# A change to a kernel

A Trainium2 kernel in raw Bass. Each change is traced through the code before it is run; then its result is given, and at the end why.

## The inputs

From the reference program:

~~~python
D_MODEL = 1024
BATCH = 1
SEQ = 1024
DEPTH = 1
CHUNK = 64
Q_BLOCK = 128
A_HEADS = 8
A_HEAD_DIM = 64
B_Q_HEADS = 16
B_KV_HEADS = 2
B_GROUP = B_Q_HEADS // B_KV_HEADS
B_HEAD_DIM = 64
WINDOW = 128
WINDOW_CHUNKS = WINDOW // CHUNK
NUM_BUCKETS = 32
MAX_DISTANCE = 128
TOTAL_HEADS = A_HEADS + B_Q_HEADS
D_FF = 4 * D_MODEL
DEEPNORM_ALPHA = (2 * DEPTH) ** 0.25
DEEPNORM_BETA = (8 * DEPTH) ** -0.25
LN_EPS = 1e-5
NEG_INF = -1e30
A_QK_WIDTH = A_HEADS * 2 * A_HEAD_DIM
A_V_WIDTH = A_HEADS * 2 * A_HEAD_DIM
B_Q_WIDTH = B_Q_HEADS * B_HEAD_DIM
B_KV_WIDTH = B_KV_HEADS * B_HEAD_DIM
IN_WIDTH = 2 * A_QK_WIDTH + A_V_WIDTH + B_Q_WIDTH + 2 * B_KV_WIDTH + 2 * D_MODEL
kernel_name = 'hybrid_diffattn_swa_sink_gated_deepnorm'
_drawn_inputs = setup_inputs
def setup_inputs(seed: int = 0) -> dict:
    key = jax.random.key(seed)
    ks = jax.random.split(key, 24)
    nrm = jax.random.normal
    f_in = D_MODEL ** -0.5
    col_scale = jnp.concatenate([
        jnp.ones((2 * A_QK_WIDTH,)), jnp.full((A_V_WIDTH,), DEEPNORM_BETA),
        jnp.ones((B_Q_WIDTH + B_KV_WIDTH,)), jnp.full((B_KV_WIDTH,), DEEPNORM_BETA),
        jnp.ones((2 * D_MODEL,))]) * f_in
    return {
        'x': nrm(ks[0], (BATCH, SEQ, D_MODEL)),
        'ln_in_g': 1.0 + 0.02 * nrm(ks[1], (D_MODEL,)),
        'ln_in_b': 0.02 * nrm(ks[2], (D_MODEL,)),
        'rel_bias': 0.5 * nrm(ks[3], (NUM_BUCKETS, TOTAL_HEADS)),
        'w_in': nrm(ks[4], (DEPTH, D_MODEL, IN_WIDTH)) * col_scale,
        'lambda_q1': 0.1 * nrm(ks[5], (DEPTH, A_HEAD_DIM)),
        'lambda_k1': 0.1 * nrm(ks[6], (DEPTH, A_HEAD_DIM)),
        'lambda_q2': 0.1 * nrm(ks[7], (DEPTH, A_HEAD_DIM)),
        'lambda_k2': 0.1 * nrm(ks[8], (DEPTH, A_HEAD_DIM)),
        'subln_g': 1.0 + 0.02 * nrm(ks[9], (DEPTH, 2 * A_HEAD_DIM)),
        'sinks': 0.5 * nrm(ks[10], (DEPTH, B_Q_HEADS)),
        'w_branch_a': nrm(ks[11], (DEPTH, A_V_WIDTH, D_MODEL)) * (DEEPNORM_BETA * A_V_WIDTH ** -0.5),
        'w_branch_b': nrm(ks[12], (DEPTH, B_Q_WIDTH, D_MODEL)) * (DEEPNORM_BETA * B_Q_WIDTH ** -0.5),
        'w_out': nrm(ks[13], (DEPTH, D_MODEL, D_MODEL)) * (DEEPNORM_BETA * f_in),
        'ln1_g': 1.0 + 0.02 * nrm(ks[14], (DEPTH, D_MODEL)),
        'ln1_b': 0.02 * nrm(ks[15], (DEPTH, D_MODEL)),
        'w_ff1': nrm(ks[16], (DEPTH, D_MODEL, D_FF)) * (DEEPNORM_BETA * f_in),
        'w_ff2': nrm(ks[17], (DEPTH, D_FF, D_MODEL)) * (DEEPNORM_BETA * D_FF ** -0.5),
        'ln2_g': 1.0 + 0.02 * nrm(ks[18], (DEPTH, D_MODEL)),
        'ln2_b': 0.02 * nrm(ks[19], (DEPTH, D_MODEL)),
    }
def setup_inputs(seed=0):
    import zlib
    import numpy as np
    out = dict(_drawn_inputs(seed))
    spreads = {}
    factors = {'lambda_q1': 200.0,
     'lambda_k1': 5.041,
     'lambda_q2': 7.362,
     'lambda_k2': 8.0,
     'subln_g': 26.971,
     'sinks': 200.0,
     'w_branch_b': 14.882,
     'ln1_g': 7.881,
     'ln1_b': 7.885,
     'ln2_g': 24.738,
     'ln2_b': 24.024}
    for name, (base, spread) in spreads.items():
        noise = np.random.default_rng([zlib.crc32(name.encode()), seed]).standard_normal(out[name].shape)
        drawn = base * np.exp(spread * noise) if base else spread * noise
        out[name] = __import__('jax').numpy.asarray(drawn.astype(out[name].dtype))
    for name, factor in factors.items():
        out[name] = (out[name] * factor).astype(out[name].dtype)
    return out
~~~

## The kernel

This version passes the check below. Parts that the changes do not touch are left out, as marked.

~~~python
import math
from contextlib import ExitStack
import numpy as np
import concourse.bass as bass
from concourse import mybir
F32 = mybir.dt.float32
F32R = mybir.dt.float32r
ALU = mybir.AluOpType
ACT = mybir.ActivationFunctionType
P = 128
SEQ = 1024
DM = 1024
KT = DM // P
NT = SEQ // P
HALF = 512
# ... lines 16 to 21 left out
D_FF = 4 * DM
FF_STEPS = D_FF // (2 * P)
ALPHA = 2.0 ** 0.25
# ... lines 25 to 30 left out
Q_A, K_A, V_A, Q_B, K_B, V_B, G_A, G_B = 0, 1024, 2048, 3072, 4096, 4224, 4352, 5376
TILES = ([(k, h) for h in range(A_HEADS) for k in ("qa", "ka", "va")]
# ... lines 33 to 35 left out
TILE = {t: n for n, t in enumerate(TILES)}
FF0 = TILE[("ff", 0)]
# ... lines 38 to 55 left out
MLP_FREED = freed(False, 2 * FF0 - 1)
BATCHES = []
for _h in range(A_HEADS):
    for _i in range(NT):
        if _i > 0:
            BATCHES += [("pa", _h, _i - 1, b) for b in range(1 + (_i - 1) // 4)]
        elif _h > 0:
# ... lines 63 to 67 left out
BATCHES += [("pb", s, b) for s in range(B_STEPS) for b in range(2 if s % NT else 1)]
BATCHES += [(kind, t, b) for kind in ("ya", "h1") for t in range(NT) for b in range(2)]
BATCH = {b: n for n, b in enumerate(BATCHES)}
SCORES = [("a", h, i, m, c) for h in range(A_HEADS) for i in range(NT) for c in range(1 + i // 4) for m in range(2)]
# ... lines 72 to 77 stand in the diff
    o_spill = nc.dram_tensor("o_spill", (SEQ, DM), F32, kind="Internal").ap()
    mix_spill = nc.dram_tensor("mix_spill", (KT, P, SEQ), F32, kind="Internal").ap()
    bias_line = nc.dram_tensor("bias_line", (A_HEADS + B_HEADS, LINE), F32, kind="Internal").ap()
    bias_rows = nc.dram_tensor("bias_rows", (A_HEADS + B_HEADS, P, LINE), F32, kind="Internal").ap()
    with ExitStack() as ctx:
        def sb(name, shape, dt=F32):
            return ctx.enter_context(nc.sbuf_tensor(name, shape, dt))
        def sem(name):
            return ctx.enter_context(nc.semaphore(name))
        y_at = -(-nc.sbuf_base // 32) * 32
        y = [sb("y_hi", [P, KT, SEQ], F32R), sb("y_lo", [P, KT, SEQ], F32R)]
        aux = [nc.alloc_sbuf_tensor_at(f"aux{i}", [P, 2, SEQ], F32, offset=y_at + (i * KT + 6) * SEQ * 4) for i in range(2)]
        hT = [sb("hT_hi", [P, KT, SEQ], F32R), sb("hT_lo", [P, KT, SEQ], F32R)]
        p_more = nc.alloc_sbuf_tensor_at("p_more", [P, 2, SEQ], F32R, offset=y_at + 4 * KT * SEQ * 4)
        res = sb("res", [P, NT, DM])
        mix = sb("mix", [P, 4, SEQ])
        w_raw = sb("w_raw", [P, KT, P])
        w = [sb("w_hi", [P, 2, KT, P], F32R), sb("w_lo", [P, 2, KT, P], F32R)]
        o_buf = sb("o_buf", [P, DM])
        bias_b_buf = sb("bias_b_buf", [P, DM])
# ... lines 98 to 109 left out
        s_b = mix[:, 0:2, :].rearrange("p s k -> p (s k)")[:, 0:1568].rearrange("p (s c k) -> p s c k", s=2, c=4)
        p_b = mix[:, 2:4, 0:768]
        o_sum = o_buf[:, 0:512].rearrange("p (s e) -> p s e", s=2)
        o_rows = o_buf[:, 512:1024].rearrange("p (s e) -> p s e", s=4)
        s_a = mix[:, 0:4, :].rearrange("p (s m) k -> p s m k", m=2)
# ... lines 115 to 117 left out
        ln_mid = [mix[:, 0, :], mix[:, 1, :]]
        line_sb = mix[0:A_HEADS + B_HEADS, 2, 0:LINE]
        gb_rows = mix[0:2 * KT, 2, HALF:HALF + P]
        gb_cols = small[:, 224:224 + 2 * KT]
        h_full = mix[:, 0:2, :].rearrange("p s (j q) -> p (s j) q", j=2)
        onehot = mix[0:BUCKETS, 3, 0:LINE]
# ... lines 124 to 133 stand in the diff
        lam_e = small[:, 4:8]
        sink = small[:, 8:24]
        mean_var = small[:, 240:248]
        rstd = small[:, 252:256]
# ... lines 138 to 143 left out
        neg_mean = small[:, 248:252]
        sink_b, neg_sink = (small[:, 160 + 16 * n:176 + 16 * n].rearrange("p (g c) -> p g c", c=4) for n in range(2))
        mx4, neg_max4, sums4, inv4 = (small[:, 192 + 8 * n:200 + 8 * n].rearrange("p (s c) -> p s c", s=2) for n in range(4))
        sq_sum = small[:, 72:136].rearrange("p (t h) -> p t h", h=A_HEADS)
        std = small[:, 256:260]
# ... lines 149 to 154 stand in the diff
        gb_turned = sem("gb_turned")
        h_turned = sem("h_turned")
        h_hi = sem("h_hi")
        h_full_done = sem("h_full_done")
# ... lines 159 to 164 left out
        raw_loaded = sem("raw_loaded")
        w_hi_done = sem("w_hi_done")
        w_lo_done = sem("w_lo_done")
        gemm_done = sem("gemm_done")
        freed_act = sem("freed_act")
        freed_dve = sem("freed_dve")
# ... lines 171 to 173 left out
        tr_lo = sem("tr_lo")
# ... lines 175 to 193 left out
        ln_centred = sem("ln_centred")
        ln_gain = sem("ln_gain")
        ln_done = sem("ln_done")
# ... lines 197 to 211 left out
        res_loaded = [sem(f"res_loaded{t}") for t in range(NT)]
        wo_loaded = [sem(f"wo_loaded{t}") for t in range(KT)]
        wo_hi = sem("wo_hi")
        wo_lo = [sem("wo_lo_pool"), sem("wo_lo_dve")]
# ... lines 216 to 225 stand in the diff
        lam_dve = sem("lam_dve")
        eps_ready = sem("eps_ready")
        dve_chain = sem("dve_chain")
        stored = sem("stored")
        y_norm = sem("y_norm")
        sq_done = sem("sq_done")
        mean_ready = sem("mean_ready")
        block = ctx.enter_context(nc.Block())
# ... lines 234 to 236 left out
        def w_source(kind, n):
            cols = {"qa": Q_A, "ka": K_A, "va": V_A, "kb": K_B, "vb": V_B, "ga": G_A, "gb": G_B}
            if kind == "qb":
                src = w_in[0].rearrange("(t p) c -> p t c", p=P)
                return [(w_raw[:, :, g * HD:(g + 1) * HD],
                         src[:, :, Q_B + (n + 8 * g) * HD:Q_B + (n + 8 * g + 1) * HD]) for g in range(2)]
            if kind == "mb":
                return [(w_raw[g * HD:(g + 1) * HD, :, :],
                         w_branch_b[0, g * HALF:(g + 1) * HALF, n * P:(n + 1) * P].rearrange("(t p) c -> p t c", p=HD))
                        for g in range(2)]
            if kind in cols:
                src = w_in[0, :, cols[kind] + n * P:cols[kind] + (n + 1) * P]
            elif kind == "ma":
                src = w_branch_a[0, :, n * P:(n + 1) * P]
            else:
                src = w_ff1[0, :, n * P:(n + 1) * P]
            src = src.rearrange("(t p) c -> p t c", p=P)
            return [(w_raw[:, g * 4:g * 4 + 4, :], src[:, g * 4:g * 4 + 4, :]) for g in range(2)]
        def row(a):
# ... lines 256 to 294 left out
        def _(sp):
# ... lines 296 to 342 left out
            for n in range(2, FF0):
# ... lines 344 to 361 left out
                if n >= 3 and TILES[n - 3][0] == "mb":
# ... lines 363 to 368 left out
                    sp.dma_start(res[:, c, :], o_spill[c * P:(c + 1) * P, :]).then_inc(o_loaded[c], 16)
                if kind == "ga" and i >= 4:
                    sp.wait_ge(mix_stored[i - 4], 32)
                    sp.dma_start(mix[:, i - 4, :], mix_spill[i - 4]).then_inc(mix_loaded[i - 4], 16)
                if n >= 3 and TILES[n - 3][0] == "ma" and TILES[n - 3][1] < 4:
                    c = TILES[n - 3][1]
                    sp.wait_ge(mixed, 2 * (c + 1))
                    sp.dma_start(mix[:, c, :], mix_spill[c + 4]).then_inc(mix_loaded[c], 16)
                if kind == "ma" and i == 0:
                    sp.wait_ge(scores_read, SCORE[("b", B_STEPS // NT - 1, NT - 1, 1, 0)] + 1)
                    constants(ln_in_loaded, (ln_in[0], row(ln_in_g)), (ln_in[1], row(ln_in_b)))
                if kind == "ma" and i == KT - 1:
                    load_weights(n + 1)
                    for t in range(NT):
# ... lines 383 to 386 left out
                        sp.dma_start(mix[:, t % 4, :], w_out[0, t * P:(t + 1) * P, :]).then_inc(wo_loaded[t], 16)
# ... lines 388 to 391 left out
                    for n in (4, 5):
                        sp.wait_ge(*wo_split(n))
                    sp.dma_start(ln_mid[0], row(ln1_g)).then_inc(late_loaded, 16)
# ... lines 395 to 424 stand in the diff
            for c in range(4):
                sp.wait_ge(mix_stored[c], 32)
        @block.tensor
        def _(pe):
            def three(bank, lhs, rhs, start, stop):
                pe.matmul(bank, lhs[0], rhs[0], start=start, stop=False)
                pe.matmul(bank, lhs[0], rhs[1], start=False, stop=False)
                return pe.matmul(bank, lhs[1], rhs[0], start=False, stop=stop)
            def group(n, half, kts=range(KT)):
                g = POS[(n, half)]
                if kts[0] == 0:
                    pe.wait_ge(w_lo_done, n + 1)
                    if g >= 2:
                        act = TILES[ORDER[g - 2][0]][0] in FREED_BY_ACT
                        pe.wait_ge(freed_act if act else freed_dve, freed(act, g - 2))
                right = y if TILES[n][0] in ("ma", "mb") else hT
                for t in kts:
                    mm = three(GEMM[g % 2][:, :], [a[:, n % 2, t, :] for a in w],
                               [a[:, t, half * HALF:(half + 1) * HALF] for a in right], t == 0, t == KT - 1)
                if kts[-1] == KT - 1:
                    mm.then_inc(gemm_done, 1)
            def transposes(batch):
                n = BATCH[batch]
                if n >= 2:
                    pe.wait_ge(tr_lo, n - 1)
                for at, src in probs_tiles(batch):
                    mm = pe.transpose(TR[n % 2][:, at * P:(at + 1) * P], src, ident[:, :])
                mm.then_inc(tr_done, 1)
            def scores(units, k_slot, pieces):
                if units[1] >= 3:
                    pe.wait_ge(scores_read, units[1] - 2)
                for queries, keys, at in pieces:
                    for left, right in ((0, 0), (0, 1), (1, 0)):
                        for m in range(2):
                            rows = slice(m * HD, (m + 1) * HD)
                            mm = pe.matmul(SC[units[m] % 3][:, at:at + keys.stop - keys.start], queries[left][rows],
# ... lines 461 to 597 left out
            for n in range(KT):
                pe.wait_ge(merged_lo, 2 * n + 2)
                pe.wait_ge(*wo_split(n))
                for g in range(4):
                    t, half = g // 2, g % 2
                    mm = three(RING[g][:, :], [a[:, n, t * P:(t + 1) * P] for a in hT],
                               [a[:, n, half * HALF:(half + 1) * HALF] for a in y], n == 0, n == KT - 1)
                    if n == KT - 1:
                        mm.then_inc(ring_done, 1)
            def h1_transposed(t):
                pe.wait_ge(ln_done, NT + t + 1)
                for b in range(2):
                    transposes(("h1", t, b))
            ring = 4
            for t in range(2, NT):
                for half in range(2):
                    pe.wait_ge(ring_read, ring - 3)
                    for n in range(KT):
                        mm = three(RING[ring % 4][:, :], [a[:, n, t * P:(t + 1) * P] for a in hT],
                                   [a[:, n, half * HALF:(half + 1) * HALF] for a in y], n == 0, n == KT - 1)
                    mm.then_inc(ring_done, 1)
                    ring += 1
# ... lines 620 to 661 stand in the diff
            def split_weights(upto):
                while splits[0] <= min(upto, len(TILES) - 1):
                    n = splits[0]
                    act.wait_ge(raw_loaded, 32 * (n + 1))
                    if n >= 2:
                        act.wait_ge(gemm_done, LAST[n - 2] + 1)
                    act.activation(w[0][:, n % 2], w_raw[:, :, :], ACT.Copy).then_inc(w_hi_done, 1)
                    splits[0] += 1
            def batch_hi(batch, scale=1.0):
                act.wait_ge(tr_done, BATCH[batch] + 1)
                for dst, src in batch_views(batch, 0):
                    ins = act.activation(dst, src, ACT.Copy, scale=scale)
                ins.then_inc(tr_hi, 1)
            def group_hi(n, half):
                kind, h = TILES[n]
                g = POS[(n, half)]
                act.wait_ge(gemm_done, g + 1)
                cols = slice(half * HALF, (half + 1) * HALF)
                src = GEMM[g % 2][:, :]
                if kind == "qa":
                    act.activation(q[0][:, h % 2, cols], src, ACT.Copy, scale=SCALE).then_inc(qk_hi, 1)
                elif kind == "qb":
                    act.activation(q_b[0][:, half, h % 2, :], src, ACT.Copy, scale=SCALE).then_inc(qk_hi, 1)
                elif kind in ("ka", "kb"):
                    act.activation(k[0][:, h % 2, cols], src, ACT.Copy).then_inc(qk_hi, 1)
                elif kind in ("va", "vb"):
                    act.activation(vT[:, cols], src, ACT.Copy).then_inc(freed_act, 1)
                else:
                    act.activation(res[:, h, cols], src, ACT.Sigmoid).then_inc(freed_act, 1)
            def deviation(n):
                act.wait_ge(var_ready, n + 1)
                act.activation(std[:, n % 4:n % 4 + 1], mean_var[:, 2 * (n % 4) + 1:2 * (n % 4) + 2], ACT.Sqrt, bias=eps).then_inc(std_done, 1)
            def normed(t):
                s = t % 4
                act.wait_ge(rstd_ready, t + 1)
                act.activation(res[:, t, :], res[:, t, :], ACT.Identity, bias=neg_mean[:, s:s + 1], scale=rstd[:, s:s + 1]).then_inc(ln_done, 1)
            def tokens_hi(n):
                act.wait_ge(h_full_done, n + 1)
                act.activation(hT[0][:, n % KT, n // KT * HALF:(n // KT + 1) * HALF], h_full[:, n % 4, :], ACT.Copy).then_inc(h_hi, 1)
# ... lines 701 to 709 stand in the diff
            for t in range(4):
                deviation(t)
                if t:
                    normed(t - 1)
            normed(3)
            split_weights(0)
            for n in range(KT):
# ... lines 717 to 721 left out
                if n == 3:
                    act.wait_ge(line_done, 1)
                    act.activation(line_sb, SC[0][0:A_HEADS + B_HEADS, 0:LINE], ACT.Copy).then_inc(line_sb_done, 1)
# ... lines 725 to 744 left out
            def out_rows(n, h, i):
# ... lines 746 to 752 left out
                act.activation(unused[:, :], o_sum[:, n % 2, 0:P], ACT.Square, scale=inv[:, i % 4, 0:1],
                               accum_out=sq_sum[:, i, h:h + 1]).then_inc(sq_done, 1)
# ... lines 755 to 843 left out
            for kind in ("b", "a"):
                for c in range(KT):
# ... lines 846 to 856 left out
                    if kind == "a":
                        act.wait_ge(tr_lo, BATCH[("ya", c, 1)] + 1)
# ... lines 859 to 863 left out
                if kind == "b":
                    act.wait_ge(sq_done, A_HEADS * NT)
                    act.activation(sq_sum[:, :, :], sq_sum[:, :, :], ACT.Sqrt, bias=eps, scale=1.0 / P).then_inc(y_norm, 1)
                for c in range(KT):
                    split_weights(TILE[("m" + kind, c)] + 1)
                    if kind == "a":
                        for half in range(2):
                            if c == KT - 1 and half:
                                act.wait_ge(gemm_done, 2 * TILE[("ma", KT - 1)] + 2)
                                out_hi(0)
                            act.wait_ge(mixed, 2 * c + half + 1)
                            cols = slice(half * HALF, (half + 1) * HALF)
                            act.activation(hT[0][:, c, cols], res[:, c, cols], ACT.Copy).then_inc(merged_hi, 1)
            for n in range(1, KT):
                out_hi(n)
            for t in range(NT):
                deviation(NT + t)
                if t >= 1:
                    for b in range(2):
# ... lines 883 to 909 stand in the diff
        def _(pool):
            splits = [0]
            def split_weights(upto):
                while splits[0] <= min(upto, len(TILES) - 1):
                    n = splits[0]
                    pool.wait_ge(w_hi_done, n + 1)
                    for at in range(0, KT, 2):
                        ins = pool.tensor_tensor(w[1][:, n % 2, at:at + 2], w_raw[:, at:at + 2, :], w[0][:, n % 2, at:at + 2].bitcast(F32), ALU.subtract)
                    ins.then_inc(w_lo_done, 1)
                    splits[0] += 1
            def gain(g, t):
                pool.tensor_tensor(res[:, t, :], res[:, t, :], g, ALU.mult).then_inc(ln_gain, 1)
            def bias_a_rest(h):
                slot = h % 2
                pool.wait_ge(bias_loaded[slot], 16 * (h // 2 + 1))
                pool.tensor_copy(bias_a[:, slot, 0:SEQ - 2 * P], bias_a[:, slot, SEQ - 2 * P:SEQ - 2 * P + 1].broadcast_to([P, SEQ - 2 * P])).then_inc(bias_ready, 1)
            pool.memset(eps, EPS).then_inc(eps_ready, 1)
            split_weights(0)
            for n in range(2 * KT):
                kt, cols = n % KT, slice(n // KT * HALF, (n // KT + 1) * HALF)
                pool.wait_ge(h_hi, n + 1)
                for at in range(0, HALF, HALF // 2):
                    half_cols = slice(cols.start + at, cols.start + at + HALF // 2)
                    ins = pool.tensor_tensor(hT[1][:, kt, half_cols], h_full[:, n % 4, at:at + HALF // 2], hT[0][:, kt, half_cols].bitcast(F32), ALU.subtract)
                ins.then_inc(h_lo, 1)
# ... lines 935 to 970 left out
            def rows_in(t):
                pool.wait_ge(res_loaded[t], 16)
                for at in range(0, DM, HALF):
                    ins = pool.tensor_tensor(res[:, t, at:at + HALF], res[:, t, at:at + HALF], ln_in[0][:, at:at + HALF], ALU.mult)
                ins.then_inc(h_gained, 1)
                pool.wait_ge(h_gained, t + 1)
                for at in range(0, DM, HALF):
                    ins = pool.tensor_tensor(res[:, t, at:at + HALF], res[:, t, at:at + HALF], ln_in[1][:, at:at + HALF], ALU.add)
                ins.then_inc(h_rows, 1)
            pool.wait_ge(ln_in_loaded, 32)
            for n in WO_POOL:
                pool.wait_ge(wo_hi, n + 1)
                for at in range(0, DM, HALF):
                    ins = pool.tensor_tensor(y[1][:, n, at:at + HALF], mix[:, n % 4, at:at + HALF], y[0][:, n, at:at + HALF].bitcast(F32), ALU.subtract)
                ins.then_inc(wo_lo[0], 1)
# ... lines 986 to 1015 stand in the diff
            def link(ins):
                ticks[0] += 1
                ins.then_inc(dve_chain, 1)
                dve.wait_ge(dve_chain, ticks[0])
            def batch_lo(batch, scale=None):
                dve.wait_ge(tr_hi, BATCH[batch] + 1)
                for (dst, src), (hi, _) in zip(batch_views(batch, 1), batch_views(batch, 0)):
                    if scale is None:
                        ins = dve.tensor_tensor(dst, src, hi.bitcast(F32), ALU.subtract)
                    else:
                        ins = dve.scalar_tensor_tensor(dst, src, scale, hi.bitcast(F32), ALU.mult, ALU.subtract)
                ins.then_inc(tr_lo, 1)
            def qk_lo(n, half):
# ... lines 1029 to 1031 left out
                cols = slice(half * HALF, (half + 1) * HALF)
                if kind == "qb":
                    hi, lo = (t[:, half, h % 2, :] for t in q_b)
                else:
                    hi, lo = (t[:, h % 2, cols] for t in (q if kind == "qa" else k))
                dve.scalar_tensor_tensor(lo, GEMM[g % 2][:, :], 1.0 if kind in ("ka", "kb") else SCALE, hi.bitcast(F32), ALU.mult, ALU.subtract).then_inc(freed_dve, 1)
            def moments(n, t):
                s = n % 4
                for half in range(2):
                    ins = dve.bn_stats(stats[:, 6 * half:6 * half + 6], res[:, t, half * HALF:(half + 1) * HALF])
# ... lines 1042 to 1057 left out
            def norm(n, t, shift):
                s = n % 4
                if n < 2 * NT:
                    dve.wait_ge(var_ready, n + 1)
                    dve.scalar_tensor_tensor(res[:, t, :], res[:, t, :], neg_mean[:, s:s + 1], ln_mid[0], ALU.add, ALU.mult).then_inc(ln_gain, 1)
                dve.wait_ge(std_done, n + 1)
                link(dve.reciprocal(rstd[:, s:s + 1], std[:, s:s + 1]))
                dve.wait_ge(ln_gain, n + 1 - NT)
                dve.scalar_tensor_tensor(res[:, t, :], res[:, t, :], rstd[:, s:s + 1], shift, ALU.mult, ALU.add).then_inc(ln_done, 1)
# ... lines 1067 to 1251 left out
            for c in range(KT):
                for half in range(2):
                    cols = slice(half * HALF, (half + 1) * HALF)
# ... lines 1255 to 1257 left out
                    dve.wait_ge(freed_dve, freed(False, 2 * TILE[("ma", c)] + half))
                    dve.tensor_tensor(res[:, c, cols], res[:, c, cols], mix[:, c % 4, cols], ALU.add).then_inc(mixed, 1)
                    if c or half:
                        merged_low(2 * c + half - 1)
            for n in range(KT):
                if n not in WO_POOL:
                    dve.wait_ge(wo_hi, n + 1)
                    dve.tensor_tensor(y[1][:, n, :], mix[:, n % 4, :], y[0][:, n, :].bitcast(F32), ALU.subtract).then_inc(wo_lo[1], 1)
# ... lines 1266 to 1268 left out
            for t in range(NT):
                dve.wait_ge(h_rows, t + 1)
                for half in range(2):
                    cols = slice(half * HALF, (half + 1) * HALF)
                    dve.wait_ge(ring_done, ring + 1)
                    dve.scalar_tensor_tensor(res[:, t, cols], res[:, t, cols], ALPHA, RING[ring % 4][:, :], ALU.mult, ALU.add).then_inc(ring_read, 1)
                    ring += 1
                dve.wait_ge(ring_read, ring)
# ... lines 1277 to 1279 left out
                norm(NT + t, t, ln_mid[1])
                if t >= 1:
                    for b in range(2):
# ... lines 1283 to 1330 stand in the diff
    rel = np.arange(LINE) - NEAR
    half, exact = BUCKETS // 2, BUCKETS // 4
    n = np.abs(rel)
# ... lines 1334 to 1337 left out
def kernel(**inputs):
# ... lines 1339 to 1349 left out
    args.append(nc.dram_tensor("out_0_dram", (1, SEQ, DM), _mybir.dt.float32, kind="ExternalOutput").ap())
# ... lines 1351 to 1353 left out
~~~

## The check

Each version is built for the chip and then run in the instruction-level simulator with its race detector on. The run must end, and the outputs must be finite and agree with the reference within bounds. A version can fail by a data race, a semaphore race, a deadlock, NaN or inf, wrong values, a read of memory that it has not written, or a refusal by the build. The simulator fills memory that was never written with NaN and refuses most reads of bytes that still belong to an earlier tile.

## Change 1, to the kernel above

~~~diff
--- before.py
+++ after.py
@@ -72,6 +72,14 @@
 SCORES += [("b", s // NT, s % NT, m, 0) for s in range(B_STEPS) for m in range(2)]
 SCORE = {s: n for n, s in enumerate(SCORES)}
 HALVES = [2, 1, 1, 1, 1, 2, 2, 2]
+FF_ORDER = [(0, 0), (0, 1), (1, 1), (1, 0)]
+U_SLOT = [0, 2, 3, 5]
+PRODUCTS, QUARTER = 7, 4
+PER_STEP = PRODUCTS * QUARTER
+RING0 = 2 * NT
+TAIL0 = RING0 + PER_STEP * (FF_STEPS - 1)
+TAIL = [4, 5, 6, 7, 0, 1, 2, 3]
+TAIL_W2 = [0, 1, 5, 6]
 def program(nc, x, ln_in_g, ln_in_b, rel_bias, w_in, lambda_q1, lambda_k1, lambda_q2, lambda_k2, subln_g, sinks,
             w_branch_a, w_branch_b, w_out, ln1_g, ln1_b, w_ff1, w_ff2, ln2_g, ln2_b, bucket_onehot, identity, out):
     x_spill = nc.dram_tensor("x_spill", (SEQ, DM), F32, kind="Internal").ap()
@@ -124,10 +132,19 @@
         table = mix[0:BUCKETS, 3, 512:512 + A_HEADS + B_HEADS]
         lam_rows = mix[:, 3, 600:600 + 4 * HD].rearrange("p (n d) -> p n d", n=4)
         ln_late = [o_buf[:, :], bias_b_buf[:, :]]
-        u = [t[:, 0:4, :].rearrange("p (s n) q -> p s n q", n=2) for t in y]
-        w2 = [t[:, 4:8, :].rearrange("p (s n) c -> p s n c", n=2) for t in y]
-        w2_raw = mix[:, 0:2, :]
-        u_full = mix[:, 2:4, :]
+        y_full = [nc.alloc_sbuf_tensor_at(f"y_full{i}", [P, KT, SEQ], F32, offset=y_at + i * KT * SEQ * 4) for i in range(2)]
+        (u, w2), (u_full, w2_full) = (
+            [[t[:, :, :].rearrange("p s k -> p (s k)")[:, at:at + PRODUCTS * HALF].rearrange("p (s q) -> p s q", s=PRODUCTS) for t in pair]
+             for at in (0, PRODUCTS * HALF)] for pair in (y, y_full))
+        u_full, w2_full = u_full[1], w2_full[1]
+        first_sum = [t[:, 7, :].rearrange("p (t c) -> p t c", t=2) for t in y_full]
+        sums_of = [[first_sum[t // 2][:, t % 2, :] for t in range(QUARTER)],
+                   [mix[:, 2 + t // 2, t % 2 * HALF:(t % 2 + 1) * HALF] for t in range(QUARTER)],
+                   [res[:, 4 + t, HALF:DM] for t in range(QUARTER)],
+                   [res[:, 4 + t, 0:HALF] for t in range(QUARTER)],
+                   [mix[:, t // 2, t % 2 * HALF:(t % 2 + 1) * HALF] for t in range(QUARTER)],
+                   [res[:, t, 0:HALF] for t in range(QUARTER)],
+                   [res[:, t, HALF:DM] for t in range(QUARTER)]]
         eps = small[:, 0:1]
         neg_lam = small[:, 1:2]
         sub_g = small[:, 2:3]
@@ -149,6 +166,7 @@
         banks = [ctx.enter_context(nc.psum_tensor(f"bank{i}", [P, HALF], F32)) for i in range(8)]
         GEMM, SC, TR, PV = banks[0:2], banks[2:5], banks[5:7], banks[7]
         RING = [banks[2], banks[3], banks[4], banks[7]]
+        RING6 = RING + [banks[5], banks[6]]
         ln_in_loaded = sem("ln_in_loaded")
         table_loaded = sem("table_loaded")
         gb_loaded = sem("gb_loaded")
@@ -216,10 +234,13 @@
         late_loaded = sem("late_loaded")
         ring_done = sem("ring_done")
         ring_read = sem("ring_read")
-        w2_loaded = sem("w2_loaded")
+        w2_loaded = [sem("w2_top_loaded"), sem("w2_bottom_loaded")]
+        w2_formed = sem("w2_formed")
         w2_hi = sem("w2_hi")
         w2_lo = sem("w2_lo")
         u_full_done = sem("u_full_done")
+        u_formed = sem("u_formed")
+        folded = sem("folded")
         u_hi = sem("u_hi")
         u_lo = sem("u_lo")
         lam_act = sem("lam_act")
@@ -395,30 +416,38 @@
                     sp.dma_start(ln_mid[1], row(ln1_b)).then_inc(late_loaded, 16)
             ff1 = w_ff1[0].rearrange("(t p) c -> p t c", p=P)
             ff2 = w_ff2[0].rearrange("(n p) c -> p n c", p=P)
-            def load_step(s, tiles=2):
-                row_tile, col = s * 2, [s * (2 * P) + (n + 1) * P for n in range(tiles)]
-                if not isinstance(s, int):
-                    row_tile, col = sp.snap(row_tile), [sp.snap(c) for c in col]
-                for n in range(tiles):
-                    sp.wait_ge(w_lo_done, s * 2 + (FF0 + n + 1))
-                    for g in range(2):
-                        sp.dma_start(w_raw[:, g * 4:g * 4 + 4, :], ff1[:, g * 4:g * 4 + 4, bass.ds(col[n], P)]).then_inc(raw_loaded, 16)
-                    if n == 0:
-                        if not isinstance(s, int) or s:
-                            sp.wait_ge(w2_lo, s)
-                        else:
-                            sp.wait_ge(ln_done, 2 * NT)
-                        sp.dma_start(w2_raw, ff2[:, bass.ds(row_tile, 2), :]).then_inc(w2_loaded, 16)
-            load_step(0)
+            def load_w2(s, row):
+                if row == 0:
+                    sp.wait_ge(ring_done, s * PER_STEP + (RING0 - PER_STEP + 2 * QUARTER) if not isinstance(s, int) or s else RING0)
+                else:
+                    sp.wait_ge(ring_done, s * PER_STEP + RING0)
+                at = s * 2 + row
+                src = ff2[:, bass.ds(at if isinstance(s, int) else sp.snap(at), 1), :]
+                sp.dma_start(w2_full[:, 5 * row:5 * row + 2, :], src.rearrange("p n (h c) -> p (n h) c", h=2)).then_inc(w2_loaded[row], 16)
+            def load_ff1(s, n):
+                sp.wait_ge(w_lo_done, s * 2 + (FF0 + n))
+                col = s * (2 * P) + n * P
+                col = col if isinstance(s, int) else sp.snap(col)
+                for g in range(2):
+                    sp.dma_start(w_raw[:, g * 4:g * 4 + 4, :], ff1[:, g * 4:g * 4 + 4, bass.ds(col, P)]).then_inc(raw_loaded, 16)
+            load_ff1(0, 1)
             sp.wait_ge(h_rows, NT)
             sp.dma_start(ln_late[0], row(ln2_g)).then_inc(late_loaded, 16)
             sp.dma_start(ln_late[1], row(ln2_b)).then_inc(late_loaded, 16)
+            load_w2(0, 0)
+            load_w2(0, 1)
+            load_ff1(0, 2)
             with sp.Fori(1, FF_STEPS - 1) as s:
-                load_step(s)
-            load_step(FF_STEPS - 1, tiles=1)
+                load_w2(s, 0)
+                load_ff1(s, 1)
+                load_w2(s, 1)
+                load_ff1(s, 2)
+            load_w2(FF_STEPS - 1, 0)
+            load_ff1(FF_STEPS - 1, 1)
+            load_w2(FF_STEPS - 1, 1)
             for t in range(NT):
                 sp.wait_ge(ln_done, 2 * NT + t + 1)
-                sp.dma_start(out[0, t * P:(t + 1) * P, :], res[:, t, :]).then_inc(stored, 16)
+                sp.dma_start(out[0, TAIL[t] * P:(TAIL[t] + 1) * P, :], res[:, TAIL[t], :]).then_inc(stored, 16)
             sp.wait_ge(stored, 16 * NT)
             sp.wait_ge(spilled, 16 * NT)
             sp.wait_ge(line_dram, 16)
@@ -620,42 +649,53 @@
                     if t == 2 and half == 0:
                         h1_transposed(0)
                 h1_transposed(t - 1)
-            def hidden(s, n, half):
+            def hidden(s, k):
+                n, half = FF_ORDER[k]
                 pe.wait_ge(w_lo_done, s * 2 + (FF0 + n + 1))
-                pe.wait_ge(freed_dve, s * 4 + (MLP_FREED + 2 * n + half - 1))
+                pe.wait_ge(freed_dve, s * 4 + (MLP_FREED + k - 1))
                 for t in range(KT):
-                    mm = three(GEMM[half][:, :], [a[:, n, t, :] for a in w],
+                    mm = three(GEMM[k % 2][:, :], [a[:, n, t, :] for a in w],
                                [a[:, t, half * HALF:(half + 1) * HALF] for a in hT], t == 0, t == KT - 1)
                 mm.then_inc(gemm_done, 1)
-            def result(s, slot):
-                pe.wait_ge(u_lo, s * 4)
-                pe.wait_ge(w2_lo, s)
+            def result(s):
+                for i in range(PRODUCTS):
+                    pe.wait_ge(w2_lo, s * PRODUCTS + (i + 1))
+                    pe.wait_ge(u_lo, s * PRODUCTS + (i + 1))
+                    for t in range(QUARTER):
+                        j = i * QUARTER + t
+                        pe.wait_ge(ring_read, s * PER_STEP + (RING0 + max(j - 5, 0)))
+                        three(RING6[j % 6][:, :], [a[:, i, t * P:(t + 1) * P] for a in u],
+                              [a[:, i, :] for a in w2], True, True).then_inc(ring_done, 1)
+            def last_result():
+                s = FF_STEPS - 1
+                pe.wait_ge(w2_lo, s * PRODUCTS + 4)
                 for g in range(2 * NT):
-                    t, half = g // 2, g % 2
-                    pe.wait_ge(ring_read, s * 2 * NT + (g - 3))
+                    t, half = TAIL[g // 2], g % 2
+                    if g % NT == 0:
+                        pe.wait_ge(u_lo, s * PRODUCTS + 3 + g // NT)
+                    pe.wait_ge(ring_read, TAIL0 + max(g - 3, 0))
+                    left = [U_SLOT[k] for k in ((0, 3) if t < 4 else (1, 2))]
                     for n in range(2):
-                        mm = three(RING[g % 4][:, :], [a[:, slot, n, t * P:(t + 1) * P] for a in u],
-                                   [a[:, slot, n, half * HALF:(half + 1) * HALF] for a in w2], n == 0, n == 1)
+                        mm = three(RING[g % 4][:, :], [a[:, left[n], t % 4 * P:(t % 4 + 1) * P] for a in u],
+                                   [a[:, 5 * n + half, :] for a in w2], n == 0, n == 1)
                     mm.then_inc(ring_done, 1)
-            for n in range(2):
-                for half in range(2):
-                    if n == 0 and half == 1:
-                        pe.wait_ge(ln_done, 2 * NT)
-                        for b in range(2):
-                            transposes(("h1", NT - 1, b))
-                    if n == 0:
-                        pe.wait_ge(tr_lo, BATCH[("h1", 4 * half + 3, 1)] + 1)
-                    hidden(0, n, half)
-            def pe_step(s, slot):
-                for n in range(2):
-                    for half in range(2):
-                        hidden(s, n, half)
-                result(s, 1 - slot)
-            pe_step(1, 1)
-            with pe.Fori(1, FF_STEPS // 2) as pair:
-                for slot in range(2):
-                    pe_step(pair * 2 + slot, slot)
-            result(FF_STEPS, 1)
+            for piece in range(4):
+                n, half = FF_ORDER[piece]
+                if piece == 1:
+                    pe.wait_ge(ln_done, 2 * NT)
+                    for b in range(2):
+                        transposes(("h1", NT - 1, b))
+                if n == 0:
+                    pe.wait_ge(tr_lo, BATCH[("h1", 4 * half + 3, 1)] + 1)
+                hidden(0, piece)
+            result(0)
+            with pe.Fori(1, FF_STEPS - 1) as s:
+                for piece in range(4):
+                    hidden(s, piece)
+                result(s)
+            for piece in range(4):
+                hidden(FF_STEPS - 1, piece)
+            last_result()
         @block.scalar
         def _(act):
             splits = [0]
@@ -701,9 +741,9 @@
             def centre_last(t):
                 n = 2 * NT + t
                 act.wait_ge(mean_ready, t + 1)
-                act.activation(res[:, t, :], res[:, t, :], ACT.Identity, bias=neg_mean[:, n % 4:n % 4 + 1]).then_inc(ln_centred, 1)
+                act.activation(res[:, TAIL[t], :], res[:, TAIL[t], :], ACT.Identity, bias=neg_mean[:, n % 4:n % 4 + 1]).then_inc(ln_centred, 1)
                 act.wait_ge(ln_centred, t + 1)
-                act.activation(mix[:, 2, :], res[:, t, :], ACT.Square, accum_out=mean_var[:, 2 * (n % 4) + 1:2 * (n % 4) + 2]).then_inc(sq_done, 1)
+                act.activation(mix[:, 2, :], res[:, TAIL[t], :], ACT.Square, accum_out=mean_var[:, 2 * (n % 4) + 1:2 * (n % 4) + 2]).then_inc(sq_done, 1)
                 act.wait_ge(sq_done, A_HEADS * NT + t + 1)
                 act.activation(std[:, n % 4:n % 4 + 1], mean_var[:, 2 * (n % 4) + 1:2 * (n % 4) + 2], ACT.Sqrt, bias=eps, scale=1.0 / DM).then_inc(std_done, 1)
             act.wait_ge(eps_ready, 1)
@@ -883,27 +923,39 @@
                         batch_hi(("h1", t - 1, b))
             for b in range(2):
                 batch_hi(("h1", NT - 1, b))
-            def act_step(s, slot, split=(0, 1)):
-                for n in range(2):
-                    if n in split:
-                        act.wait_ge(gemm_done, s * 4 + 2 * (FF0 + n))
-                        act.wait_ge(raw_loaded, s * 64 + 32 * (FF0 + n + 2))
-                        act.activation(w[0][:, 1 - n], w_raw[:, :, :], ACT.Copy).then_inc(w_hi_done, 1)
-                    if n == 0:
-                        act.wait_ge(ring_done, max(s, 1) * 2 * NT if isinstance(s, int) else s * 2 * NT)
-                        act.wait_ge(w2_loaded, s * 16 + 16)
-                        act.activation(w2[0][:, slot], w2_raw, ACT.Copy).then_inc(w2_hi, 1)
-                    for half in range(2):
-                        act.wait_ge(u_full_done, s * 4 + (2 * n + half + 1))
-                        cols = slice(half * HALF, (half + 1) * HALF)
-                        act.activation(u[0][:, slot, n, cols], u_full[:, n, cols], ACT.Copy).then_inc(u_hi, 1)
-            act_step(0, 0)
-            act_step(1, 1)
-            with act.Fori(1, FF_STEPS // 2 - 1) as pair:
-                for slot in range(2):
-                    act_step(pair * 2 + slot, slot)
-            act_step(FF_STEPS - 2, 0)
-            act_step(FF_STEPS - 1, 1, split=(0,))
+            def ff1_hi(s, n):
+                act.wait_ge(gemm_done, s * 4 + (2 * FF0 + 2 * n - 2))
+                act.wait_ge(raw_loaded, s * 64 + 32 * (FF0 + n + 1))
+                act.activation(w[0][:, n % 2], w_raw[:, :, :], ACT.Copy).then_inc(w_hi_done, 1)
+            def w2_high(slot):
+                act.activation(w2[0][:, slot, :], w2_full[:, slot, :], ACT.Copy).then_inc(w2_hi, 1)
+            def u_high(slot):
+                act.activation(u[0][:, slot, :], u_full[:, slot, :], ACT.Copy).then_inc(u_hi, 1)
+            ff1_hi(0, 1)
+            with act.Fori(0, FF_STEPS - 1) as s:
+                act.wait_ge(w2_formed, s * 4 + 1)
+                w2_high(0)
+                act.wait_ge(w2_formed, s * 4 + 4)
+                for slot in range(1, PRODUCTS):
+                    w2_high(slot)
+                act.wait_ge(u_formed, s * 4 + 1)
+                for slot in (0, 1):
+                    u_high(slot)
+                act.wait_ge(u_formed, s * 4 + 3)
+                for slot in (2, 3, 4):
+                    u_high(slot)
+                ff1_hi(s, 2)
+                act.wait_ge(u_formed, s * 4 + 4)
+                for slot in (5, 6):
+                    u_high(slot)
+                ff1_hi(s, 3)
+            last = FF_STEPS - 1
+            for slot in TAIL_W2:
+                act.wait_ge(w2_loaded[slot // 5], 16 * FF_STEPS)
+                w2_high(slot)
+            for piece in range(4):
+                act.wait_ge(u_full_done, 4 * last + piece + 1)
+                u_high(U_SLOT[piece])
             for t in range(NT):
                 centre_last(t)
         @block.gpsimd
@@ -986,30 +1038,42 @@
                 rows_in(WO_POOL.index(n))
             for t in range(len(WO_POOL), NT):
                 rows_in(t)
-            def pool_step(s, slot, split=(0, 1)):
-                for n in range(2):
-                    if n in split:
-                        pool.wait_ge(w_hi_done, s * 2 + (FF0 + n + 2))
-                        pool.tensor_tensor(w[1][:, 1 - n], w_raw[:, :, :], w[0][:, 1 - n].bitcast(F32), ALU.subtract).then_inc(w_lo_done, 1)
-                    if n == 0:
-                        pool.wait_ge(w2_hi, s + 1)
-                        pool.tensor_tensor(w2[1][:, slot], w2_raw, w2[0][:, slot].bitcast(F32), ALU.subtract).then_inc(w2_lo, 1)
-                    for half in range(2):
-                        pool.wait_ge(u_hi, s * 4 + (2 * n + half + 1))
-                        cols = slice(half * HALF, (half + 1) * HALF)
-                        pool.tensor_tensor(u[1][:, slot, n, cols], u_full[:, n, cols], u[0][:, slot, n, cols].bitcast(F32),
-                                           ALU.subtract).then_inc(u_lo, 1)
-            pool_step(0, 0)
-            pool_step(1, 1)
-            with pool.Fori(1, FF_STEPS // 2 - 1) as pair:
-                for slot in range(2):
-                    pool_step(pair * 2 + slot, slot)
-            pool_step(FF_STEPS - 2, 0)
-            pool_step(FF_STEPS - 1, 1, split=(0,))
+            def ff1_lo(s, n):
+                pool.wait_ge(w_hi_done, s * 2 + (FF0 + n + 1))
+                pool.tensor_tensor(w[1][:, n % 2], w_raw[:, :, :], w[0][:, n % 2].bitcast(F32), ALU.subtract).then_inc(w_lo_done, 1)
+            def w2_low(s, n, slot):
+                pool.wait_ge(w2_hi, s * PRODUCTS + (n + 1))
+                pool.tensor_tensor(w2[1][:, slot, :], w2_full[:, slot, :], w2[0][:, slot, :].bitcast(F32), ALU.subtract).then_inc(w2_lo, 1)
+            def u_low(s, n, slot):
+                pool.wait_ge(u_hi, s * PRODUCTS + (n + 1))
+                pool.tensor_tensor(u[1][:, slot, :], u_full[:, slot, :], u[0][:, slot, :].bitcast(F32), ALU.subtract).then_inc(u_lo, 1)
+            ff1_lo(0, 1)
+            with pool.Fori(0, FF_STEPS - 1) as s:
+                for slot in range(PRODUCTS):
+                    w2_low(s, slot, slot)
+                u_low(s, 0, 0)
+                pool.wait_ge(u_formed, s * 4 + 3)
+                for slot in (1, 2, 3):
+                    u_low(s, slot, slot)
+                ff1_lo(s, 2)
+                pool.wait_ge(u_formed, s * 4 + 4)
+                for slot in (4, 5, 6):
+                    u_low(s, slot, slot)
+                ff1_lo(s, 3)
+            last = FF_STEPS - 1
+            pool.wait_ge(ring_read, TAIL0)
+            for n in range(2):
+                w2_low(last, n, TAIL_W2[n])
+            for n in range(2):
+                pool.tensor_tensor(res[:, 2 * n:2 * n + 2, 0:HALF], res[:, 2 * n:2 * n + 2, 0:HALF], first_sum[n], ALU.add).then_inc(folded, 1)
+            for n in range(2, 4):
+                w2_low(last, n, TAIL_W2[n])
+            for piece in range(4):
+                u_low(last, piece, U_SLOT[piece])
             pool.wait_ge(late_loaded, 64)
             for t in range(NT):
                 pool.wait_ge(std_done, 2 * NT + t + 1)
-                gain(ln_late[0], t)
+                gain(ln_late[0], TAIL[t])
         @block.vector
         def _(dve):
             ticks = [0]
@@ -1283,48 +1347,92 @@
                         batch_lo(("h1", t - 1, b))
             for b in range(2):
                 batch_lo(("h1", NT - 1, b))
-            def square(s, n, half):
-                cols = slice(half * HALF, (half + 1) * HALF)
-                k = 2 * n + half
+            def square(s, k):
                 dve.wait_ge(gemm_done, s * 4 + (2 * FF0 + k + 1))
-                if not isinstance(s, int) or s:
-                    dve.wait_ge(u_lo, s * 4 + (k - 3))
-                dve.tensor_scalar(u_full[:, n, cols], GEMM[half][:, :], 0.0, None, ALU.max).then_inc(freed_dve, 1)
+                block = u_full[:, U_SLOT[k], :]
+                dve.tensor_scalar(block, GEMM[k % 2][:, :], 0.0, None, ALU.max).then_inc(freed_dve, 1)
                 dve.wait_ge(freed_dve, s * 4 + (MLP_FREED + k + 1))
-                dve.tensor_tensor(u_full[:, n, cols], u_full[:, n, cols], u_full[:, n, cols], ALU.mult).then_inc(u_full_done, 1)
+                dve.tensor_tensor(block, block, block, ALU.mult).then_inc(u_full_done, 1)
+            def form(blocks, dst, a, op, b, signal):
+                dve.tensor_tensor(blocks[:, dst, :], blocks[:, a, :], blocks[:, b, :], op).then_inc(signal, 1)
             def dve_step(s):
-                for n in range(2):
-                    for half in range(2):
-                        square(s, n, half)
-                for g in range(2 * NT):
-                    t, cols = g // 2, slice(g % 2 * HALF, (g % 2 + 1) * HALF)
-                    dve.wait_ge(ring_done, s * 2 * NT + (g + 1))
-                    if isinstance(s, int) and s == 1:
-                        ins = dve.scalar_tensor_tensor(res[:, t, cols], res[:, t, cols], ALPHA, RING[g % 4][:, :], ALU.mult, ALU.add)
+                dve.wait_ge(w2_loaded[0], s * 16 + 16)
+                form(w2_full, 2, 1, ALU.subtract, 0, w2_formed)
+                square(s, 0)
+                dve.wait_ge(w2_loaded[1], s * 16 + 16)
+                dve.wait_ge(w2_formed, s * 4 + 1)
+                form(w2_full, 4, 6, ALU.subtract, 2, w2_formed)
+                dve.wait_ge(w2_formed, s * 4 + 2)
+                form(w2_full, 3, 5, ALU.subtract, 4, w2_formed)
+                form(w2_full, 1, 6, ALU.subtract, 1, w2_formed)
+                square(s, 1)
+                dve.wait_ge(u_full_done, s * 4 + 2)
+                form(u_full, 1, 0, ALU.subtract, 2, u_formed)
+                if isinstance(s, int):
+                    for t in range(0, QUARTER, 2):
+                        dve.tensor_tensor(res[:, t:t + 2, HALF:DM], res[:, t:t + 2, HALF:DM], res[:, 4 + t:6 + t, HALF:DM], ALU.subtract)
+                square(s, 2)
+                dve.wait_ge(u_formed, s * 4 + 1)
+                dve.wait_ge(u_full_done, s * 4 + 3)
+                form(u_full, 4, 3, ALU.subtract, 1, u_formed)
+                form(u_full, 2, 2, ALU.add, 3, u_formed)
+                square(s, 3)
+                dve.wait_ge(u_full_done, s * 4 + 4)
+                form(u_full, 6, 5, ALU.subtract, 4, u_formed)
+                for j in range(PER_STEP):
+                    i, total = j // QUARTER, sums_of[j // QUARTER][j % QUARTER]
+                    dve.wait_ge(ring_done, s * PER_STEP + (RING0 + j + 1))
+                    bank = RING6[j % 6][:, :]
+                    if not isinstance(s, int):
+                        ins = dve.tensor_tensor(total, total, bank, ALU.add)
+                    elif i in (0, 1, 4):
+                        ins = dve.tensor_copy(total, bank)
                     else:
-                        ins = dve.tensor_tensor(res[:, t, cols], res[:, t, cols], RING[g % 4][:, :], ALU.add)
+                        ins = dve.scalar_tensor_tensor(total, total, ALPHA, bank, ALU.mult, ALU.add)
                     ins.then_inc(ring_read, 1)
+            dve_step(0)
+            with dve.Fori(1, FF_STEPS - 1) as s:
+                dve_step(s)
+            def fold(a, b):
+                return dve.tensor_tensor(a, a, b, ALU.add)
+            p6, p7 = ([mix[:, at + n, :].rearrange("p (t c) -> p t c", t=2) for n in range(2)] for at in (0, 2))
+            right, low_left, low_right = ([res[:, at + 2 * n:at + 2 * n + 2, cols] for n in range(2)]
+                                          for at, cols in ((0, slice(HALF, DM)), (4, slice(0, HALF)), (4, slice(HALF, DM))))
+            dve.wait_ge(ring_read, TAIL0)
             for n in range(2):
-                for half in range(2):
-                    square(0, n, half)
-            dve_step(1)
-            with dve.Fori(1, FF_STEPS // 2) as pair:
-                for slot in range(2):
-                    dve_step(pair * 2 + slot)
+                ins = fold(p6[n], first_sum[n])
+            link(ins)
+            square(FF_STEPS - 1, 0)
+            for n in range(2):
+                fold(p7[n], p6[n])
+            for n in range(2):
+                ins = fold(right[n], low_right[n])
+            link(ins)
+            square(FF_STEPS - 1, 1)
+            for n in range(2):
+                fold(low_left[n], p7[n])
+            square(FF_STEPS - 1, 2)
+            for n in range(2):
+                fold(low_right[n], p7[n])
+            for n in range(2):
+                ins = fold(right[n], p6[n])
+            link(ins)
+            square(FF_STEPS - 1, 3)
+            dve.wait_ge(folded, 2)
             for t in range(NT + 2):
                 if t < NT:
                     for half in range(2):
                         cols, g = slice(half * HALF, (half + 1) * HALF), 2 * t + half
-                        dve.wait_ge(ring_done, 2 * NT * FF_STEPS + g + 1)
-                        dve.tensor_tensor_reduce(out=res[:, t, cols], in0=res[:, t, cols], in1=RING[g % 4][:, :], scale=1.0, scalar=0.0,
+                        dve.wait_ge(ring_done, TAIL0 + g + 1)
+                        dve.tensor_tensor_reduce(out=res[:, TAIL[t], cols], in0=res[:, TAIL[t], cols], in1=RING[g % 4][:, :], scale=1.0, scalar=0.0,
                                                  op0=ALU.add, op1=ALU.add, accum_out=stats[:, half:half + 1]).then_inc(ring_read, 1)
-                    dve.wait_ge(ring_read, 2 * NT * FF_STEPS + 2 * t + 2)
+                    dve.wait_ge(ring_read, TAIL0 + 2 * t + 2)
                     link(dve.tensor_tensor(stats[:, 2:3], stats[:, 0:1], stats[:, 1:2], ALU.add))
                     dve.tensor_scalar(neg_mean[:, t % 4:t % 4 + 1], stats[:, 2:3], -1.0 / DM, None, ALU.mult).then_inc(mean_ready, 1)
                 if t == 2:
                     dve.wait_ge(late_loaded, 64)
                 if t >= 2:
-                    norm(2 * NT + t - 2, t - 2, ln_late[1])
+                    norm(2 * NT + t - 2, TAIL[t - 2], ln_late[1])
 _INS = ['x', 'ln_in_g', 'ln_in_b', 'rel_bias', 'w_in', 'lambda_q1', 'lambda_k1', 'lambda_q2', 'lambda_k2', 'subln_g',
         'sinks', 'w_branch_a', 'w_branch_b', 'w_out', 'ln1_g', 'ln1_b', 'w_ff1', 'w_ff2', 'ln2_g', 'ln2_b']
 def bucket_table():
~~~

### Trace

1. Hunks in order.
- Constants: `FF_ORDER`, `U_SLOT = [0, 2, 3, 5]`, 7 products of 4 groups, `PER_STEP` 28, `RING0` 16, `TAIL0` = 16 + 28*15 = 436, `TAIL`, `TAIL_W2`.
- Buffers: `y_full` aliases y as F32. `u` takes columns 0..3583, `w2` 3584..7167 and `first_sum` 7168..8191. `u_full` and `w2_full` lie over y_lo. `sums_of` uses y row 7, mix and res.
- `RING6` adds banks 5 and 6.
- Semaphores: `w2_loaded` becomes two; `w2_formed`, `u_formed` and `folded` are new.
- SP: `load_w2` and `load_ff1` replace `load_step`; stores follow `TAIL`.
- PE: `hidden(s, k)`, `result(s)`, `last_result`.
- ACT: `centre_last` indexes `TAIL`; new high splits. Pool: in-place low splits, a fold, `gain` on `TAIL`. DVE: forms, sums, folds, tail.

2. Algebra. w2 slots 0,1,5,6 load as B11,B12,B21,B22. The forms give slot 2 = B12-B11, slot 4 = B22-slot2, slot 3 = B21-slot4, slot 1 = B22-B12. For u, slots 0,2,3,5 are A11,A21,A22,A12, then slot 1 = A11-A21, slot 4 = A22-slot1, slot 2 = A21+A22, slot 6 = A12-slot4. This is the seven-product Winograd scheme. C11 = s0+s5, C12 = s6+s2+s4+s0, C21 = s3+s1+s4+s0, C22 = s2+s1+s4+s0. The folds make p6 = s4+s0, p7 = s1+p6, right += low_right and p6, and both low halves += p7; Pool adds `first_sum` to the left top. All four agree.

3. Residual. `right` receives `low_right`, which carries ALPHA*h. Step 0 first subtracts res[4+t] from res[t] in the right half, so that term cancels. The subtract has no increment, but `square(s, 2)` then waits on a later DVE completion before j = 24 reads it. Closed.

4. Does Pool destroy `w2_full` or `u_full` too early? `w2_low(s,0,0)` needs `w2_hi` s*7+1, and ACT issued that after `w2_formed` s*4+1, the only form reading slot 0. Slots 1..6 wait through ACT for `w2_formed` s*4+4. `u_low` slot 0 follows `u_formed` 1; slots 1,2,3 follow 3; slots 4,5,6 follow 4, after form 6 has read slots 4 and 5. Closed.

5. Reuse across steps. `load_w2(s,0)` waits `ring_done` s*28-4: for s = 1 that is 24, products 0 and 1 of step 0. Row 1 waits s*28+16, 44 for s = 1. DVE writes slot 2 and the u slots only after its own wait for all 28 groups. ACT's high writes follow those forms. At s = 15 row 0 waits 416 and row 1 waits 436. Closed.

6. PSUM. Group j waits `ring_read` base+max(j-5,0): j = 6 reuses bank 0 of six after one read, j = 27 needs 22 reads. Each step starts drained, so 28 % 6 = 4 does no harm. Banks 5 and 6 were TR; PE waited `tr_lo` for ("h1", 7, 1) in piece 1 before `result(0)`. `hidden` k waits MLP_FREED+4s+k-1, which is its bank's last use. The tail uses four banks with g-3. Closed.

7. Deadlock? ff1 loads are tiles 1, 2, (1,1)=3 up to (15,1)=31. ACT `ff1_hi(s,3)` needs tile 2s+3, behind `load_w2(s+1,0)`, which needs products 0 and 1; their u splits precede `ff1_hi(s,3)` on ACT and Pool. `ff1_hi(s,2)` needs `load_ff1(s,2)`, behind `load_w2(s,1)`, which needs only step s-1. For s = 14 the chain ends at `load_ff1(15,1)`. No cycle.

8. Tail counts. `last_result` waits `w2_lo` 109 and `u_lo` 108 for tokens 512..1023 (slots 2,3), then 109 for slots 0,5. Pool supplies 105+4 of each. `folded` reaches 2 before the DVE tail, and each DVE fold chain passes a `link`. ACT's scratch write to mix[:,2] follows `mean_ready`, after p7's last read. Closed.

9. Which waits left with `load_step`? The old `load_step(0)` held `sp.wait_ge(ln_done, 2 * NT)` before the w2 load, hence before the two `ln_late` DMAs. Buffers first: row 0 and 1 of w2 now go to y_lo, and `ring_done` 16 ends its old readers, so the data does not need that wait. mix[:,0:2], which holds `ln_mid`, is overwritten only by DVE itself.

10. The same removed wait and the semaphore `late_loaded`. SP issues `ln_mid[0]` and `ln_mid[1]`, each `.then_inc(late_loaded, 16)`, total 32. Next come `load_ff1(0, 1)`, which waits `w_lo_done` FF0+1, then `sp.wait_ge(h_rows, NT)`, then the two `ln_late` DMAs on the same `late_loaded`, total 64. The consumer of `ln_mid` is DVE's `norm(NT + t, t, ln_mid[1])`; it needs a wait for 32 before it. That wait line is in the omitted lines, but 64 cannot serve there in the earlier version: the `ln_late` loads stood behind `ln_done` 16, which that norm produces.

11. Does `h_rows` 8 order the new loads after DVE's wait for 32? `h_rows` comes from Pool's `rows_in(t)`: `res_loaded[t]`, `ln_in` arithmetic, and the WO_POOL splits after `wo_hi`. None of the printed lines there waits for DVE's norm or for `late_loaded`. DVE's part in the weight splits precedes its norm loop. `w_lo_done` FF0+1 is a weight split from before. So all four DMAs may be in flight while DVE waits for 32.

12. Does SP issue order save it? Both pairs come from SP, but the Trainium skill's DMA page says that completion is not FIFO per issuing engine and that with DMAs in flight sharing one semaphore, early engine completions of a later DMA can fill the count. So 32 can be met by a mix of `ln_mid` and `ln_late` increments, with a gain or shift row not fully landed. The old wait made DVE's last norm, and so its wait, precede the second pair.

13. Weighing. Algebra, slot reuse, banks and queue progress hold. The open fault is `late_loaded`: its 32 threshold is no longer separated from the second pair's increments. It is an ordering fault whichever way timing falls, and a detector of unordered increments would report it before any value differs. The consumer's wait line is unseen, which leaves some doubt. The forecast is a semaphore race.

Verdict before the run: it fails with a semaphore race (chance of passing: 23 in 100).

### Result

The version failed with a semaphore race.

~~~text
SemaphoreRace: SP (I-425) increments semaphore 206:late_loaded from 32 to 48 and is not ordered after DVE (I-13867)'s wait for it >= 32, which can be met by SP (I-419) (incremented it to 16), SP (I-420) (incremented it to 32) and also by SP (I-420) (incremented it to 32) and this update: on hardware the wait may pass after either.
~~~

## Trying a fix

Steps 9 to 12 found this: I-419 and I-420 are the `ln_mid` loads to 32, SP I-425 is the first `ln_late` load (32 to 48), and DVE I-13867 is the wait for 32. The repair tried is to order I-425 after that wait; `ln_done` 16 does.

~~~diff
--- before.py
+++ after.py
@@ -433,4 +433,5 @@
             load_ff1(0, 1)
             sp.wait_ge(h_rows, NT)
+            sp.wait_ge(ln_done, 2 * NT)
             sp.dma_start(ln_late[0], row(ln2_g)).then_inc(late_loaded, 16)
             sp.dma_start(ln_late[1], row(ln2_b)).then_inc(late_loaded, 16)
~~~

DVE's last `norm` of the middle layer raises `ln_done` to 16 after its wait for 32, so both `ln_late` increments now follow that wait. No cycle appears: `load_ff1(0, 1)` stays ahead of the new wait, and those norms need no later SP load. The `w2_loaded` waits are ordered through products already. The remaining risk is a second fault in the new sums, folds or slot reuse that the first one hid. Chance of passing: 80 in 100.

The patched version passed the check.

The pass confirms the order that the restored wait supplies; the patched version was not run on a chip. It cures the fault. It gives up letting the `ln_late` pair, `load_w2(0, 0)` and `load_w2(0, 1)` issue before `ln_done` reaches 16. `load_ff1(0, 2)` could not do so anyway: it waits for the split that follows ACT's `ff1_hi(0, 1)`, and ACT reaches that only after the transposes of the last `h1` tile, before which PE waits for `ln_done` 16. A separate semaphore for the `ln_late` pair, with both waits for 64 changed, would avoid that. Where DVE's wait for 32 stands is inferred from left-out lines.

## Why change 1 failed

The message says that the wait for 32 may be met with the later load's increment. The Trainium skill's DMA page gives the ground: completion is not FIFO per issuing engine, and a later DMA's engine completions can fill the count. Before the change, the `ln_done` wait inside `load_step(0)` kept the second pair behind the middle norms. On a chip DVE could read an `ln_mid` row that has not fully landed. That harm is possible; no chip run shows it.

The trace in hindsight. The forecast was right. Steps 9 to 12 decided it, and they hold.

Recounted: the pairs give 32 and 64, `ln_done` reaches 16 after the eight middle norms, `TAIL0` is 436, and row 0 of w2 waits for 24 at s = 1.

Step 10 inferred DVE's wait for 32 from left-out lines; the message confirms it. Step 11 judged from the printed lines of Pool only, and the message bears it out. The patched version restores the wait. Its pass also agrees, in the simulator, with steps 2 to 8 on the seven products, slots, banks and progress, whose lines it keeps.

To carry over. When a rewrite removes a load routine, list each wait inside it and ask which later DMAs it also held back. Check this above all where a later DMA increments a semaphore on which another engine still waits for a lower count. Such an increment is safe when it is ordered after that wait, or after the increments that the wait counts; it races when it is ordered after neither.
